# A change to a kernel

A Trainium2 kernel in raw Bass. Each change is traced through the code before it is run; then its result is given, and at the end why.

## The inputs

From the reference program:

~~~python
D_MODEL = 2048
BATCH = 1
SEQ = 256
DEPTH = 1
GRID_W = 64
CTX_LEN = 256
N_MIXERS = 3
N_MOD = 6
MLP_HIDDEN = 4 * D_MODEL
NORM_EPS = 1e-6
FNET_GROUPS = 8
FNET_GROUP_DIM = D_MODEL // FNET_GROUPS
HGRN_EXPAND = 128
HGRN_HEADS = D_MODEL // HGRN_EXPAND
HGRN_DK = HGRN_EXPAND
HGRN_DV = D_MODEL // HGRN_HEADS
HGRN_F = HGRN_HEADS * HGRN_DK
HGRN_CHUNK = 16
DIFF_HEAD_DIM = 128
DIFF_HEADS = D_MODEL // (2 * DIFF_HEAD_DIM)
DIFF_V_DIM = 2 * DIFF_HEAD_DIM
Q_BLOCK = 128
ROPE_BASE = 10000.0
F32 = jnp.float32
CHUNK = 64
HEAD_DIM = 128
N_HEADS_SB = 8
N_HEADS_FOX = 8
W_SB = N_HEADS_SB * HEAD_DIM
W_FOX = N_HEADS_FOX * HEAD_DIM
MIX_WIDTH = W_SB + W_FOX
IN_COLS = 3 * W_SB + 3 * W_FOX + N_HEADS_FOX
D_FF = 4 * D_MODEL
EPS = 1e-6
_drawn_inputs = setup_inputs
def setup_inputs(seed=0):
    out = dict(first_inputs(seed))
    for name, value in second_inputs(seed + 1).items():
        if name != "x":
            out[name + "_2"] = value
    return out
def setup_inputs(seed=0):
    import zlib
    import numpy as np
    out = dict(_drawn_inputs(seed))
    spreads = {}
    factors = {'b_mod': 3.573}
    for name, (base, spread) in spreads.items():
        noise = np.random.default_rng([zlib.crc32(name.encode()), seed]).standard_normal(out[name].shape)
        drawn = base * np.exp(spread * noise) if base else spread * noise
        out[name] = __import__('jax').numpy.asarray(drawn.astype(out[name].dtype))
    for name, factor in factors.items():
        out[name] = (out[name] * factor).astype(out[name].dtype)
    return out
~~~

## The kernel

This version passes the check below. Parts that the changes do not touch are left out, as marked.

~~~python
from collections import defaultdict
from contextlib import ExitStack, contextmanager
import numpy as np
import concourse.bass as bass
from concourse import mybir
P = 128
SEQ = 256
D = 2048
TT = SEQ // P
KT = D // P
CW = 512
NC = D // CW
HALVES = KT // 2
LEAD = 4
RAW = 4
QUARTERS = 4
HD = 128
HEADS = 8
GH = 4
GROUPS = 4
EPS = 1e-6
GROUP_DIM = 256
FG = D // GROUP_DIM
MASKED = -1e30
C_ID, C_GE, C_LE, C_ONE, C_SB, C_FOX = 0, 128, 256, 384, 512, 896
# ... lines 26 to 36 stand in the diff
SLOTS = {5: (("z", 0),), 7: (("z", 1), ("mid", 0)), 10: (("z", 2), ("mid", 1), ("out", 0)),
         13: (("z", 3), ("mid", 2), ("out", 1)), 15: (("mid", 3), ("out", 2)), 18: (("out", 3),),
         21: (("turn", 0),), 23: (("turn", 1),)}
# ... lines 40 to 45 left out
class Tally:
# ... lines 47 to 49 left out
    def at(self, name, d=0):
        v = self.c[name] + d
        per = self.per.get(name, 0)
# ... lines 53 to 58 stand in the diff
        return v if self.q is None or per == 0 else self.q * per + (v - self.start * per)
    @contextmanager
    def loop(self, eng, start, stop, **per):
        before = dict(self.c)
        with eng.Fori(start, stop) as q:
            self.q, self.start, self.per = q, start, per
            yield q
        self.q, self.start, self.per = None, 0, {}
        for name in set(self.c) | set(per):
            one = self.c[name] - before.get(name, 0)
            assert one == per.get(name, 0), (name, one)
            self.c[name] = before.get(name, 0) + one * (stop - start)
def in_column(g, r):
    kind, part = divmod(g, 2)
    return kind * 3 * HEADS * HD + r * HEADS * HD + part * CW
def program(nc, x, c_in, w_mod, b_mod, norm_g, w_mlp_in, w_mlp_out, fnet_w, g_attn, w_in, b_f,
# ... lines 75 to 81 left out
    with ctx:
        def sb(name, shape, dtype=f32):
            return ctx.enter_context(nc.sbuf_tensor(name, shape, dtype))
        def sem(name):
            return ctx.enter_context(nc.semaphore(name))
        raw = sb("raw", [P, RAW, 4 * CW])
# ... lines 88 to 95 left out
        scr = sb("scr", [P, 2 * D])
# ... lines 97 to 101 left out
        cols = sb("cols", [P, V_ALL])
        silu_t = sb("silu_t", [P, 2 * KT])
        silu_c = sb("silu_c", [P, KT])
        mcol = sb("mcol", [P, 4 * KT])
        scale1 = sb("scale1", [P, KT])
        scale2 = sb("scale2", [P, KT])
        shift1 = sb("shift1", [P, KT])
# ... lines 109 to 126 left out
        ps = ctx.enter_context(nc.psum_tensor("ps", [P, 8, CW], f32))
        def lin(n):
            return ps[:, 2 * (n % 2):2 * (n % 2) + 2, :]
        def side(b):
            return ps[:, 4 + b, :]
        ident = cst[:, C_ID:C_ID + P]
# ... lines 133 to 139 stand in the diff
                return grow[:, g * D // 2:(g + 1) * D // 2].rearrange("p (d n) -> p d n", d=2)
            return acc[:, :, (g - 2) * CW:(g - 1) * CW]
        gated_last = scr[:, 0:TT * CW].rearrange("p (t n) -> p t n", t=TT)
        relu = scr[:, 0:TT * CW].rearrange("p (t n) -> p t n", t=TT)
        hidden = scr[:, TT * CW:2 * TT * CW].rearrange("p (t n) -> p t n", t=TT)
        tables = extra[:, :].rearrange("p (t n) -> p t n", t=2)
# ... lines 146 to 150 left out
        heads = scr[:, TT * CW:2 * TT * CW].rearrange("p (t n) -> p t n", t=TT)
        normed = scr[:, 2 * TT * CW:3 * TT * CW].rearrange("p (t n) -> p t n", t=TT)
        sel = scr[0:HEADS, 3 * TT * CW:4 * TT * CW].rearrange("p (h n) -> p h n", h=HEADS)
        zs = extra[:, 0:768].rearrange("p (b n) -> p b n", b=2)
# ... lines 155 to 161 stand in the diff
        x_in, cst_in, dft_in, vec_in = sem("x_in"), sem("cst_in"), sem("dft_in"), sem("vec_in")
# ... lines 163 to 169 stand in the diff
        part_summed, part_read, part_cols = sem("part_summed"), sem("part_read"), sem("part_cols")
        squared = sem("squared")
        ms_ready, sd_ready, rstd_ready = sem("ms_ready"), sem("sd_ready"), sem("rstd_ready")
        yn_ready, rstd_q_ready = sem("yn_ready"), sem("rstd_q_ready")
        seq_done, seq_taken = sem("seq_done"), sem("seq_taken")
        scaled, dft_done = sem("scaled"), sem("dft_done")
        dft_high, dft_low = sem("dft_high"), sem("dft_low")
# ... lines 177 to 200 left out
        @block.sync
        def _(eng):
# ... lines 203 to 210 stand in the diff
                eng.dma_start(dst, src).then_inc(raw_loaded[slot], 16)
                t.add("raw")
# ... lines 213 to 239 stand in the diff
                    chunk(w1, j * 4 * P, q * D + step * CW)
                else:
# ... lines 242 to 247 stand in the diff
                        mlp_chunk(w_mlp_in, w_mlp_out, q, pos + 2)
# ... lines 249 to 255 stand in the diff
                for j in range(2):
                    if q < QUARTERS - 1:
                        chunk(w_mlp_in, j * 4 * P, (q + 1) * D)
# ... lines 259 to 276 left out
            for part in range(2):
                piece = slice(part * D // 2, (part + 1) * D // 2)
                for tt, ready in ((1, final_second), (0, final_first)):
                    eng.wait_ge(ready, part + 1)
                    eng.dma_start(outv[:, tt, piece], acc[:, tt, piece]).then_inc(out_done, 16)
            eng.wait_ge(out_done, 16 * 4)
        @block.gpsimd
# ... lines 284 to 293 stand in the diff
            eng.wait_ge(x_updated, TT * NC)
            eng.dma_start(grow[:, :], norm_g[3:4, :].broadcast_to([P, D])).then_inc(grow_in, 16)
# ... lines 296 to 303 left out
            eng.wait_ge(mod_read, 6)
# ... lines 305 to 307 left out
            eng.dma_start(grow[:, :], g_final.broadcast_to([P, D])).then_inc(grow_in, 16)
        @block.tensor
        def _(eng):
            t = Tally()
            def half(n, hh, high, low):
                slot = t.c["half"] % LEAD
                if t.c["half"] % 2 == 0:
                    t.add("chunk")
# ... lines 316 to 322 stand in the diff
                        wh = w_high[:, slot, kk * CW:(kk + 1) * CW]
                        wl = w_low[:, slot, kk * CW:(kk + 1) * CW]
                        ah = high[:, k, tt * P:(tt + 1) * P]
                        al = low[:, k, tt * P:(tt + 1) * P]
                        dst = lin(n)[:, tt, :]
                        eng.matmul(dst, ah, wh, start=(k == 0), stop=False)
                        eng.matmul(dst, ah, wl, start=False, stop=False)
# ... lines 330 to 352 stand in the diff
                for j in range(NC):
                    last = eng.matmul(side(j), ones, mod_acc(v)[:, j * CW:(j + 1) * CW], start=True, stop=True)
                last.then_inc(mod_read, 1)
                t.add("mod_cols")
# ... lines 357 to 360 left out
            def norm_turn(first, stop):
                for i in range(first, stop):
                    j, tt = divmod(i, TT)
                    t.add("norm")
                    eng.wait_ge(xn_ready, t.c["norm"])
                    turn(ps[:, TURN_BANKS[i], :], acc[:, tt, j * CW:(j + 1) * CW]).then_inc(n_posed, 1)
# ... lines 367 to 385 left out
            def mlp(start, stop, mods=(), mods_read=0):
# ... lines 387 to 394 left out
                with t.loop(eng, start, stop, half=64, chunk=32, raw=32 + len(mods), summed=NC, up=NC, t=2 * NC):
                    for c in range(NC):
                        if c < 2:
                            eng.wait_ge(summed, t.at("summed", c - 1))
                        else:
                            eng.wait_ge(up_taken, t.at("up", -1))
                        step(c, c, h_high, h_low, h_ready if c == 0 else lambda hh: None)
                        t.add("up")
                    for c in range(NC):
                        if c < 2:
                            eng.wait_ge(up_taken, t.at("up", c - 1))
                        else:
                            eng.wait_ge(summed, t.at("summed", -1))
                        def hidden_ready(hh):
                            if c == 0 and hh % 2 == 0:
                                eng.wait_ge(t_low, t.at("t", hh + 2 - 2 * NC) if hh < 6 else t.at("t", 0))
                        step(NC + c, c, u_high, u_low, hidden_ready)
                        t.add("summed")
            eng.wait_ge(vec_in, 16 * 8)
# ... lines 414 to 421 stand in the diff
                    for tt in range(TT):
# ... lines 423 to 442 stand in the diff
                        eng.matmul(dst, tables[:, d, e * P:(e + 1) * P], seq_dft(g)[:, d, 0:SEQ],
                                   start=(d == 0), stop=False)
# ... lines 445 to 470 stand in the diff
                    eng.wait_ge(part_cols, i - 3)
# ... lines 472 to 479 stand in the diff
                for i in range(first, stop):
                    eng.wait_ge(x_updated, TT * NC + i + 1)
                    plain_turn(i, i + 1)
            turn_updated(0, 4)
            def forget_logits():
                eng.wait_ge(f_low, 1)
                for k in range(KT):
                    piece = slice(k * HEADS, (k + 1) * HEADS)
# ... lines 488 to 498 left out
            def forget_sums():
# ... lines 500 to 504 left out
                col = side(3)[:, SEQ:SEQ + 2 * HEADS]
# ... lines 506 to 508 left out
            def scores(g, i):
# ... lines 510 to 514 left out
                bank = side(1)
# ... lines 516 to 530 left out
            def middle(g, i):
# ... lines 532 to 535 left out
                bank = side(2)
# ... lines 537 to 630 left out
        def _(eng):
            t = Tally()
            def link(ins):
                ins.then_inc(act_link, 1)
                t.add("link")
                eng.wait_ge(act_link, t.at("link", 0))
# ... lines 637 to 665 left out
            def scale_turned(i, scale, shift):
# ... lines 667 to 671 left out
                for b in range(4):
# ... lines 673 to 677 left out
                    else:
                        last = eng.activation(dst, src, ACT.Identity, scale=scale[:, k:k + 1],
                                              bias=shift[:, k:k + 1])
# ... lines 681 to 723 left out
            eng.dma_start(extra[:, :].rearrange("p (t n) -> p t n", t=TT), dft.rearrange("(t p) n -> p t n", p=P))\
               .then_inc(dft_in, 16)
            eng.wait_ge(vec_ready, 1)
            eng.activation(silu_t[:, 0:KT], cols[:, V_C:V_C + KT], ACT.Exp, scale=-1.0).then_inc(silu_exp, 1)
# ... lines 728 to 733 left out
            for tt in range(TT):
                eng.activation(acc[:, tt, :], xs[:, tt, :], ACT.Copy, scale=rstd[:, tt:tt + 1])\
                   .then_inc(yn_ready, 1)
            for g in range(SEQ_AHEAD):
                eng.wait_ge(seq_done, g + 1 if g < SEQ_AHEAD - 1 else g + 2)
                for d in range(2):
# ... lines 740 to 747 stand in the diff
                for d in range(2):
                    k = 2 * g + d
# ... lines 750 to 773 stand in the diff
                if y < NC * HALVES - LEAD:
                    fnet_high()
                if y % HALVES == 7:
# ... lines 777 to 783 stand in the diff
            eng.wait_ge(mod_cols, 4)
            for i in range(TT * NC):
                if i % 2 == 0:
                    eng.wait_ge(part_cols, i // 2 + 1) if i < 6 else eng.wait_ge(mod_cols, 5)
# ... lines 788 to 798 left out
            def take_qkv(n):
# ... lines 800 to 802 left out
                if r < 2:
# ... lines 804 to 807 left out
                    dst, scale = stage, rstd_q if r == 0 else rstd
                else:
                    if g >= 2:
                        eng.wait_ge(o_ready, GH * (g - 1))
                    dst, scale = vv[:, g % 2, :, :], rstd
# ... lines 813 to 823 left out
            def score_logs(g, i):
# ... lines 825 to 832 left out
                else:
                    eng.wait_ge(mid_in, n + 1)
                    for tt, (a, b) in enumerate(((0, P), (P, 384))):
                        last = eng.activation(e[:, a:b], z[:, a:b], ACT.Exp,
                                              bias=negmax[:, tt * GH + i:tt * GH + i + 1],
# ... lines 838 to 905 left out
            for part in range(2):
                piece = acc[:, 0, part * D // 2:(part + 1) * D // 2]
                eng.activation(piece, piece, ACT.Copy, scale=rstd[:, 0:1]).then_inc(final_first, 1)
        @block.vector
        def _(eng):
            t = Tally()
            def link(ins):
                ins.then_inc(vec_link, 1)
                t.add("link")
                eng.wait_ge(vec_link, t.at("link", 0))
            def low_part():
                h = t.c["low"]
                slot = t.c["raw"] % RAW
                piece = slice((h % 2) * 2 * CW, (h % 2 + 1) * 2 * CW)
                eng.wait_ge(high_ready, t.at("low", 1))
                eng.tensor_tensor(w_low[:, h % LEAD, :], raw[:, slot, piece], w_high[:, h % LEAD, :].bitcast(f32),
                                  ALU.subtract).then_inc(raw_used if h % 2 else low_first, 1)
                t.add("low")
                if h % 2:
                    t.add("raw")
            def mod_tile(v, kk):
# ... lines 927 to 948 stand in the diff
                for j in range(NC):
                    piece = grow[:, j * CW:(j + 1) * CW]
                    ins = eng.tensor_tensor(piece, side(j), piece, ALU.mult)
                return ins
            def mean_square():
# ... lines 954 to 956 left out
                eng.tensor_scalar(ms[:, :], ms[:, :], 1.0 / D, EPS, ALU.mult, ALU.add).then_inc(ms_ready, 1)
            def invert():
                eng.wait_ge(sd_ready, t.c["root"])
                eng.reciprocal(rstd[:, :], sd[:, :]).then_inc(rstd_ready, 1)
                eng.wait_ge(rstd_ready, t.c["root"])
            def gate(c, dst=None):
                if dst is None:
                    eng.wait_ge(squared, t.c["squared"])
                else:
                    eng.wait_ge(summed, t.c["summed"])
                piece = acc[:, :, c * CW:(c + 1) * CW]
                row = grow[:, c * CW:(c + 1) * CW].unsqueeze(1).to_broadcast([P, TT, CW])
                eng.tensor_tensor(piece if dst is None else dst, piece, row, ALU.mult).then_inc(gated, 1)
                t.add("gated")
            def update(i, last=None):
                j, tt = divmod(i, TT)
                src = acc[:, tt, j * CW:(j + 1) * CW] if last is None or j < NC - 1 else last[:, tt, :]
                piece = xs[:, tt, j * CW:(j + 1) * CW]
                if i == 0:
                    eng.wait_ge(gated, t.c["gated"])
                eng.scalar_tensor_tensor(out=piece, in0=src, scalar=rstd[:, tt:tt + 1],
                                         in1=piece, op0=ALU.mult, op1=ALU.add).then_inc(x_updated, 1)
                t.add("squared")
                t.add("updated")
            def normalize(i):
                j, tt = divmod(i, TT)
                piece = slice(j * CW, (j + 1) * CW)
                if i == 0 and t.c["updated"]:
                    eng.wait_ge(x_updated, t.c["updated"])
                eng.tensor_scalar(acc[:, tt, piece], xs[:, tt, piece], rstd[:, tt:tt + 1], None, ALU.mult)\
                   .then_inc(xn_ready, 1)
            def split_h(i):
                j, tt = divmod(i, TT)
                t.add("norm")
                src = turned[:, i % 2, :].rearrange("p (b n) -> p b n", b=4)
                high = h_high[:, 4 * j:4 * j + 4, tt * P:(tt + 1) * P]
# ... lines 993 to 997 left out
            def add_step(target, n, c):
                eng.wait_ge(half_used, t.at("done", 0))
                piece = (acc if target is None else target)[:, :, c * CW:(c + 1) * CW]
                if target is None:
                    eng.tensor_copy(piece, lin(n)).then_inc(summed, 1)
                else:
                    eng.tensor_tensor(piece, lin(n), piece, ALU.add).then_inc(summed, 1)
                t.add("summed")
                t.add("squared", TT)
            def gain(c):
                eng.wait_ge(summed, t.at("summed", 0))
# ... lines 1009 to 1011 left out
            def mlp_body(target, q=0, mods=(), ahead=True, after=None, last=None):
                for y in range(64):
                    if y % HALVES == 7:
                        t.add("done", 8)
                        if y // HALVES >= NC:
                            add_step(target, y // HALVES, y // HALVES - NC)
                    if y == 63 and last is not None:
                        last()
# ... lines 1020 to 1026 stand in the diff
                        t.add("t")
                        eng.wait_ge(t_high, t.at("t", 0))
                        high = u_high[:, 4 * (c - 1):4 * c, tt * P:(tt + 1) * P]
                        eng.tensor_tensor(u_low[:, 4 * (c - 1):4 * c, tt * P:(tt + 1) * P],
                                          side(0).rearrange("p (b n) -> p b n", b=4), high.bitcast(f32),
                                          ALU.subtract).then_inc(t_low, 1)
                    if after is not None and hh == 1 and c > NC:
                        after(c - 1 - NC)
            eng.wait_ge(vec_turned, 1)
            eng.tensor_copy(cols[:, :], side(0)[:, 0:V_ALL]).then_inc(vec_ready, 1)
            eng.wait_ge(silu_exp, 1)
# ... lines 1038 to 1140 stand in the diff
                split_h(i)
                if i % 2:
                    low_part()
            eng.wait_ge(acc_init[5], 16)
            eng.wait_ge(acc_zero, 1)
# ... lines 1146 to 1152 stand in the diff
            mlp_body(acc, after=gate, last=lambda: gate(NC - 1, gated_last))
            mean_square()
            invert()
# ... lines 1156 to 1172 left out
            def forget_logit():
                eng.wait_ge(f_turned, 1)
                for tt in range(TT):
                    s = slice(tt * HEADS, (tt + 1) * HEADS)
                    last = eng.scalar_tensor_tensor(out=fl[:, s], in0=side(3)[:, s], scalar=rstd[:, tt:tt + 1],
# ... lines 1178 to 1187 left out
            def turned_qk(n, tt):
# ... lines 1189 to 1191 left out
                dst = (qT, kT)[r][:, g % 2, :, tt * P:(tt + 1) * P]
                eng.tensor_copy(dst, side(0).rearrange("p (h n) -> p h n", h=GH)).then_inc(a_turned, 1)
            def mask_scores(g, i):
# ... lines 1195 to 1204 left out
                for tt, (a, b) in enumerate(((0, P), (P, 384))):
                    last = eng.scalar_tensor_tensor(
# ... lines 1207 to 1334 left out
def kernel(x, c, ctx, c_ctx, w_mod, b_mod, norm_g, w_mlp_in, w_mlp_out, fnet_w_out, hgrn_w_in, hgrn_lb,
# ... lines 1336 to 1350 left out
    for name, a in given:
        arrays[f"in_{name}"] = a
        args.append(nc.dram_tensor(f"in_{name}", a.shape, mybir.dt.from_np(a.dtype), kind="ExternalInput").ap())
    args.append(nc.dram_tensor("out_x", (SEQ, D), mybir.dt.float32, kind="ExternalOutput").ap())
# ... lines 1355 to 1357 left out
~~~

## The check

Each version is built for the chip and then run in the instruction-level simulator with its race detector on. The run must end, and the outputs must be finite and agree with the reference within bounds. A version can fail by a data race, a semaphore race, a deadlock, NaN or inf, wrong values, a read of memory that it has not written, or a refusal by the build. The simulator fills memory that was never written with NaN and refuses most reads of bytes that still belong to an earlier tile.

## Change 1, to the kernel above

~~~diff
--- before.py
+++ after.py
@@ -26,11 +26,32 @@
 C_ALL = 1280
 V_C, V_G0, V_G2, V_GA, V_GM, V_GO = (KT * i for i in range(6))
 V_ALL = 6 * KT
-GATE_AHEAD = 15
-FNET_AFTER = range(2, 14)
 SEQ_AHEAD = 5
-GATE_ROWS = 10
-SHIFT_AT = GATE_AHEAD + len(FNET_AFTER) - KT
+GATE_ROWS = 9
+SC1, SH1, G1, SH2, SC2, G2, FNET = range(7)
+MOD_COLUMNS = (1, 0, 2, 3, 4, 5)
+EARLY_SHIFT = (1, 3, 6, 10, 14)
+BEHIND_CHUNK = (1, 1, 2, 1)
+FRONT = []
+for n in range(2 * KT):
+    early = sum(e < n for e in EARLY_SHIFT)
+    if n in EARLY_SHIFT:
+        FRONT.append((SH1, early))
+    elif n - early < KT:
+        FRONT.append((SC1, n - early))
+    else:
+        FRONT.append((SH1, n - KT))
+LATER = [(unit, kk) for unit in (G1, SH2, SC2) for kk in range(KT)]
+FRONT += [LATER.pop(0) for _ in range(2)]
+for ch in range(4 * NC):
+    FRONT.append((FNET, ch))
+    FRONT += [LATER.pop(0) for _ in range(BEHIND_CHUNK[ch % 4])]
+FRONT += LATER
+AT = {piece: n for n, piece in enumerate(FRONT)}
+ON_PE = sorted([AT[SH1, kk] for kk in range(len(EARLY_SHIFT))] + [AT[SH2, kk] for kk in (3, 5, 9, 12, 14)] +
+               [AT[SC2, kk] for kk in (0, 2, 4, 6, 8, 10, 12, 15)])
+SCALE_BANKS = (6, 7, 2, 3)
+SHIFT_BANK = 5
 MOD_AFTER = (2, 5, 8, 11, 14, 18, 22, 26)
 MOD_LOOPS = KT // len(MOD_AFTER)
 TURN_BANKS = (0, 1, 4, 5, 6, 7, 2, 3)
@@ -53,6 +74,9 @@
         return v if self.q is None or per == 0 else self.q * per + (v - self.start * per)
     def add(self, name, k=1):
         self.c[name] += k
+    def used(self, d=0):
+        n = self.c["raw"] + d
+        return self.at("raw", d - sum(p < n for p in ON_PE))
     def arrived(self):
         v = 16 * (self.c["raw"] // RAW + 1)
         per = 16 * (self.per.get("raw", 0) // RAW)
@@ -133,7 +157,7 @@
         ones = cst[:, C_ONE:C_ONE + P]
         h_high, h_low = h_both[:, :, 0, :], h_both[:, :, 1, :]
         def mod_acc(v):
-            return scr[:, 0:D] if v in (1, 3) else scr[:, D:2 * D]
+            return scr[:, 0:D] if v % 2 == 0 else scr[:, D:2 * D]
         def seq_dft(g):
             g %= SEQ_AHEAD
             if g < 2:
@@ -155,7 +179,7 @@
         ew = extra[:, 768:1536].rearrange("p (b n) -> p b n", b=2)
         negc = sb("negc", [HEADS, SEQ])
         raw_loaded = [sem(f"raw_loaded{i}") for i in range(RAW)]
-        raw_used = sem("raw_used")
+        raw_used, raw_used_pe = sem("raw_used"), sem("raw_used_pe")
         high_ready = sem("high_ready")
         low_first = sem("low_first")
         half_used = sem("half_used")
@@ -163,7 +187,8 @@
         grow_in, mask_in, sel_in = sem("grow_in"), sem("mask_in"), sem("sel_in")
         vec_turned, vec_ready = sem("vec_turned"), sem("vec_ready")
         act_link, vec_link, pool_link = sem("act_link"), sem("vec_link"), sem("pool_link")
-        silu_exp = sem("silu_exp")
+        silu_exp, silu_ready = sem("silu_exp"), sem("silu_ready")
+        shift_turned, shift_added = sem("shift_turned"), sem("shift_added")
         acc_init = [sem(f"acc_init{v}") for v in range(6)]
         mod_read = sem("mod_read")
         mod_cols = sem("mod_cols")
@@ -203,8 +228,11 @@
             t = Tally()
             def load(src, shape=None):
                 slot = t.c["raw"] % RAW
-                if t.c["raw"] >= RAW or t.q is not None:
-                    eng.wait_ge(raw_used, t.at("raw", 1 - RAW))
+                before = t.c["raw"] - RAW
+                if before in ON_PE:
+                    eng.wait_ge(raw_used_pe, ON_PE.index(before) + 1)
+                elif before >= 0 or t.q is not None:
+                    eng.wait_ge(raw_used, t.used(1 - RAW))
                 dst = raw[:, slot, :]
                 if shape is not None:
                     dst = dst.rearrange("p (k n) -> p k n", k=4)
@@ -213,27 +241,15 @@
             def chunk(w, row, col):
                 load(w[bass.ds(row, 4 * P), bass.ds(col, CW)].rearrange("(k p) n -> p k n", p=P), 4)
             def mod_tile(unit, kk):
-                load(w_mod[bass.ds(kk * P, P), unit * D:(unit + 1) * D])
-            for i in range(RAW):
-                if i == 2:
+                column = MOD_COLUMNS[unit] * D
+                load(w_mod[bass.ds(kk * P, P), column:column + D])
+            for n, (unit, k) in enumerate(FRONT):
+                if n == 2:
                     eng.wait_ge(vec_in, 16 * 8)
-                mod_tile(0, i)
-            for unit in range(2):
-                with t.loop(eng, 1 if unit == 0 else 0, KT // RAW, raw=RAW) as q:
-                    for i in range(RAW):
-                        mod_tile(unit, q * RAW + i)
-            for kk in range(GATE_AHEAD):
-                mod_tile(2, kk)
-            behind = [(2, kk) for kk in range(GATE_AHEAD, KT)] + [(3, kk) for kk in range(SHIFT_AT)]
-            for ch in range(4 * NC):
-                chunk(fnet_w, ch % 4 * 4 * P, ch // 4 * CW)
-                if ch in FNET_AFTER:
-                    mod_tile(*behind[ch - FNET_AFTER[0]])
-            for kk in range(SHIFT_AT, KT):
-                mod_tile(3, kk)
-            with t.loop(eng, 0, KT // RAW, raw=RAW) as q:
-                for i in range(RAW):
-                    mod_tile(4, q * RAW + i)
+                if unit == FNET:
+                    chunk(fnet_w, k % 4 * 4 * P, k // 4 * CW)
+                else:
+                    mod_tile(unit, k)
             def mlp_chunk(w1, w2, q, ch):
                 step, j = divmod(ch, 4)
                 if step < NC:
@@ -242,6 +258,7 @@
                     chunk(w2, q * D + j * 4 * P, (step - NC) * CW)
             chunk(w_mlp_in, 0, 0)
             chunk(w_mlp_in, 4 * P, 0)
+            eng.wait_ge(raw_used_pe, len(ON_PE))
             with t.loop(eng, 0, MOD_LOOPS, raw=32 + len(MOD_AFTER)) as q:
                 for pos in range(32):
                     if pos < 30:
@@ -249,7 +266,7 @@
                     else:
                         chunk(w_mlp_in, (pos - 30) * 4 * P, (q + 1) * D)
                     if pos in MOD_AFTER:
-                        mod_tile(5, q * len(MOD_AFTER) + MOD_AFTER.index(pos))
+                        mod_tile(G2, q * len(MOD_AFTER) + MOD_AFTER.index(pos))
             for q in range(MOD_LOOPS, QUARTERS):
                 for ch in range(2, 32):
                     mlp_chunk(w_mlp_in, w_mlp_out, q, ch)
@@ -284,10 +301,11 @@
         def _(eng):
             for v in range(6):
                 if v >= 2:
-                    eng.wait_ge(mod_read, v if v == 5 else v - 1)
+                    eng.wait_ge(mod_read, v - 1)
                 eng.memset(mod_acc(v), 0.0).then_inc(pool_link, 1)
                 eng.wait_ge(pool_link, v + 1)
-                eng.dma_start(mod_acc(v)[0:1, :], b_mod[0:1, v * D:(v + 1) * D]).then_inc(acc_init[v], 16)
+                eng.dma_start(mod_acc(v)[0:1, :], b_mod[0:1, MOD_COLUMNS[v] * D:(MOD_COLUMNS[v] + 1) * D])\
+                   .then_inc(acc_init[v], 16)
                 if v == 3:
                     eng.wait_ge(dft_done, FG)
                     eng.dma_start(grow[:, :], norm_g[1:2, :].broadcast_to([P, D])).then_inc(grow_in, 16)
@@ -316,7 +334,7 @@
                     eng.wait_ge(low_first, t.at("chunk", 0))
                 else:
                     t.add("raw")
-                    eng.wait_ge(raw_used, t.at("raw", 0))
+                    eng.wait_ge(raw_used, t.used())
                 for tt in range(TT):
                     for kk in range(2):
                         k = 2 * hh + kk
@@ -330,23 +348,49 @@
                         last = eng.matmul(dst, al, wh, start=False, stop=(k == KT - 1))
                 last.then_inc(half_used, 1)
                 t.add("half")
-            def sum_partitions_to_columns(v, place):
-                if place:
-                    eng.wait_ge(mod_cols, t.c["mod_cols"])
+            def last_read(unit, kk=KT - 1):
+                t.c["raw"] = AT[unit, kk] + 1
+                eng.wait_ge(raw_used, t.used())
+            def column_step(dst, weights, column, start, stop):
+                return eng.matmul(dst, weights, column, start=start, stop=stop, skip_group_check=True)
+            def mod_tile(unit, kk, bank):
+                n = AT[unit, kk]
+                eng.wait_ge(raw_loaded[n % RAW], 16 * (n // RAW + 1))
                 for j in range(KT):
-                    last = eng.matmul(ps[:, 3, place * KT + j:place * KT + j + 1],
-                                      mod_acc(v)[:, j * P:(j + 1) * P], ones[:, 0:1], start=True, stop=True)
+                    at = bank if unit != SC2 else SCALE_BANKS[j // 4]
+                    first = n == min(p for p in ON_PE if FRONT[p][0] == unit)
+                    last = column_step(ps[:, at, j:j + 1], raw[:, n % RAW, j * P:(j + 1) * P],
+                                       silu_c[:, kk:kk + 1], first and j % (4 if unit == SC2 else KT) == 0, False)
+                last.then_inc(raw_used_pe, 1)
+            def sum_partitions_to_columns(v, bank, started):
+                for j in range(KT):
+                    last = column_step(ps[:, bank, j:j + 1], mod_acc(v)[:, j * P:(j + 1) * P], ones[:, 0:1],
+                                       not started, True)
                 last.then_inc(mod_read, 1)
                 t.add("mod_cols")
+            def turn_shift():
+                eng.wait_ge(mod_cols, 2)
+                for e in range(2):
+                    dst = ps[:, 3, 2 * KT + e * FG:2 * KT + (e + 1) * FG]
+                    for d in range(2):
+                        last = eng.matmul(dst, tables[:, d, e * P:(e + 1) * P],
+                                          shift1[:, :].rearrange("p (g d) -> p d g", d=2)[:, d, :],
+                                          start=(d == 0), stop=(d == 1))
+                last.then_inc(shift_turned, 1)
             def sum_scale_2_by_quarters():
+                last_read(SC2, KT - 2)
+                n = AT[SC2, KT - 1]
+                eng.wait_ge(raw_loaded[n % RAW], 16 * (n // RAW + 1))
                 for part in range(4):
-                    if part < 3:
-                        eng.wait_ge(part_summed, part + 1)
-                    else:
-                        eng.wait_ge(raw_used, t.c["raw"])
-                    for j in range(4 * part, 4 * part + 4):
-                        last = eng.matmul(ps[:, TURN_BANKS[4 + part], j:j + 1],
-                                          mod_acc(4)[:, j * P:(j + 1) * P], ones[:, 0:1], start=True, stop=True)
+                    columns = range(4 * part, 4 * part + 4)
+                    for j in columns:
+                        last = column_step(ps[:, SCALE_BANKS[part], j:j + 1], raw[:, n % RAW, j * P:(j + 1) * P],
+                                           silu_c[:, KT - 1:KT], False, False)
+                    if part == 3:
+                        last.then_inc(raw_used_pe, 1)
+                    for j in columns:
+                        last = column_step(ps[:, SCALE_BANKS[part], j:j + 1], mod_acc(SC2)[:, j * P:(j + 1) * P],
+                                           ones[:, 0:1], False, True)
                     last.then_inc(part_read if part < 3 else mod_read, 1)
                 t.add("mod_cols")
             def sum_partitions_to_rows(v):
@@ -414,8 +458,6 @@
             eng.transpose(side(0)[:, 0:V_ALL], junk[0:V_ALL, 0:P], cst[0:V_ALL, C_ID:C_ID + V_ALL])\
                .then_inc(vec_turned, 1)
             eng.wait_ge(cst_in, 16)
-            eng.wait_ge(yn_ready, TT)
-            eng.wait_ge(dft_in, 16)
             def over_sequence(g):
                 for d in range(2):
                     k = 2 * g + d
@@ -423,20 +465,29 @@
                         last = eng.matmul(side(2 * (g % 2) + d), acc[:, tt, k * P:(k + 1) * P],
                                           tables[:, tt, 0:2 * SEQ], start=(tt == 0), stop=(tt == 1))
                 last.then_inc(seq_done, 1)
+            eng.wait_ge(silu_ready, 1)
+            for kk in range(3):
+                mod_tile(SH1, kk, 1)
             for g in range(SEQ_AHEAD + 2):
+                if g == 0:
+                    eng.wait_ge(yn_ready, TT)
+                    eng.wait_ge(dft_in, 16)
                 if g >= 2:
                     eng.wait_ge(seq_taken, g - 1)
                 over_sequence(g)
-            for v in range(2):
-                t.add("raw", KT)
-                eng.wait_ge(raw_used, t.c["raw"])
-                sum_partitions_to_columns(v, v)
+                if g in (1, 4):
+                    mod_tile(SH1, 3 if g == 1 else 4, 1)
+            last_read(SC1)
+            sum_partitions_to_columns(SC1, 3, False)
             for g in range(FG):
                 eng.wait_ge(scaled, g + 1)
                 if g == FG - 3:
                     over_sequence(FG - 1)
                 if g >= 2:
                     eng.wait_ge(dft_low, g - 1)
+                if g == FG - 1:
+                    last_read(SH1)
+                    sum_partitions_to_columns(SH1, 1, True)
                 for e in range(2):
                     dst = lin(g)[:, 0, e * SEQ:(e + 1) * SEQ]
                     for d in range(2):
@@ -445,26 +496,39 @@
                         last = eng.matmul(dst, tables[:, d, 2 * SEQ + e * P:2 * SEQ + (e + 1) * P],
                                           seq_dft(g)[:, d, SEQ:2 * SEQ], start=False, stop=(d == 1))
                 last.then_inc(dft_done, 1)
+            turn_shift()
             eng.wait_ge(dft_low, FG)
-            t.add("raw", GATE_AHEAD)
+            eng.wait_ge(shift_added, 1)
             for c in range(NC):
                 if c >= 2:
                     eng.wait_ge(summed, c - 1)
                 for hh in range(HALVES):
+                    ch = 4 * c + hh // 2
+                    if hh % 2 == 0:
+                        t.c["raw"] = AT[FNET, ch]
                     half(c, hh, h_high, h_low)
-                    ch = 4 * c + hh // 2
-                    if hh % 2 and ch in FNET_AFTER:
-                        t.add("raw")
                     if hh % 2 and ch == GATE_ROWS:
-                        sum_partitions_to_rows(2)
+                        last_read(G1)
+                        sum_partitions_to_rows(G1)
+                    if hh % 2 and ch in (12, 13):
+                        if ch == 12:
+                            eng.wait_ge(mod_cols, 3)
+                        mod_tile(SH2, 3 if ch == 12 else 5, SHIFT_BANK)
                 t.add("summed")
-            t.add("raw", KT - SHIFT_AT)
-            eng.wait_ge(raw_used, t.c["raw"])
+            for kk in (9, 12, 14):
+                mod_tile(SH2, kk, SHIFT_BANK)
             eng.wait_ge(summed, NC)
-            sum_partitions_to_columns(3, 2)
-            norm_turn(0, 4)
+            mod_tile(SC2, 0, None)
+            last_read(SH2)
+            sum_partitions_to_columns(SH2, SHIFT_BANK, True)
+            for kk in (2, 4, 6):
+                mod_tile(SC2, kk, None)
+            norm_turn(0, 3)
+            mod_tile(SC2, 8, None)
             eng.wait_ge(mod_cols, 4)
-            t.add("raw", KT)
+            norm_turn(3, 4)
+            for kk in (10, 12):
+                mod_tile(SC2, kk, None)
             sum_scale_2_by_quarters()
             for i in range(4, 8):
                 if i < 7:
@@ -472,8 +536,9 @@
                 else:
                     eng.wait_ge(mod_cols, 5)
                 norm_turn(i, i + 1)
+            t.c["raw"] = len(FRONT)
             mlp(0, MOD_LOOPS, MOD_AFTER)
-            sum_partitions_to_rows(5)
+            sum_partitions_to_rows(G2)
             mlp(MOD_LOOPS, QUARTERS, mods_read=6)
             t.add("stage", TT * NC)
             def turn_updated(first, stop):
@@ -740,8 +805,8 @@
                     last = eng.activation(seq_dft(g)[:, d, :], side(2 * (g % 2) + d), ACT.Copy)
                 last.then_inc(seq_taken, 1)
             eng.wait_ge(seq_taken, SEQ_AHEAD)
-            eng.wait_ge(mod_cols, 2)
-            def scale_and_shift(g):
+            eng.wait_ge(mod_cols, 1)
+            def scale_groups(g):
                 if g >= SEQ_AHEAD:
                     eng.wait_ge(seq_done, g + 1)
                     eng.wait_ge(dft_done, g - SEQ_AHEAD + 1)
@@ -750,24 +815,18 @@
                     dst = seq_dft(g)[:, d, :]
                     ins = eng.activation(dst, dst if g < SEQ_AHEAD else side(2 * (g % 2) + d), ACT.Copy,
                                          scale=scale1[:, k:k + 1])
-                link(ins)
-                for d in range(2):
-                    k = 2 * g + d
-                    at0 = seq_dft(g)[:, d, 0:1]
-                    last = eng.activation(at0, at0, ACT.Identity, bias=shift1[:, k:k + 1])
-                last.then_inc(scaled, 1)
-            scale_and_shift(0)
+                ins.then_inc(scaled, 1)
+            scale_groups(0)
             for g in range(FG):
                 if g + 1 < FG:
-                    scale_and_shift(g + 1)
+                    scale_groups(g + 1)
                 eng.wait_ge(dft_done, g + 1)
                 eng.activation(h_high[:, 2 * g:2 * g + 2, :],
                                lin(g)[:, 0, :].rearrange("p (e s) -> p e s", e=2), ACT.Copy).then_inc(dft_high, 1)
-            t.add("raw", 2 * KT + GATE_AHEAD)
             def fnet_high():
+                if t.c["high"] % 2 == 0:
+                    t.c["raw"] = AT[FNET, t.c["high"] // 2]
                 high_part()
-                if t.c["high"] % 2 == 0 and t.c["high"] // 2 - 1 in FNET_AFTER:
-                    t.add("raw")
             for _ in range(LEAD):
                 fnet_high()
             for y in range(NC * HALVES):
@@ -777,7 +836,7 @@
                     t.add("done", 8)
                     t.add("summed")
                     step_squares(acc, y // HALVES, t.c["summed"])
-            t.add("raw", KT - SHIFT_AT + KT)
+            t.c["raw"] = len(FRONT)
             root()
             residual_squares()
             root()
@@ -927,22 +986,32 @@
                 slot = t.c["raw"] % RAW
                 eng.wait_ge(raw_loaded[slot], t.arrived())
                 if t.c["raw"]:
-                    eng.wait_ge(raw_used, t.at("raw", 0))
+                    eng.wait_ge(raw_used, t.used())
                 eng.scalar_tensor_tensor(out=mod_acc(v), in0=raw[:, slot, :], scalar=silu_c[:, bass.ds(kk, 1)],
                                          in1=mod_acc(v), op0=ALU.mult, op1=ALU.add).then_inc(raw_used, 1)
                 t.add("raw")
-            def mod_columns(v, place):
+            def mod_columns(v, bank):
                 eng.wait_ge(mod_read, v + 1)
-                col = mcol[:, place * KT:(place + 1) * KT]
-                src = ps[:, 3, place * KT:(place + 1) * KT]
-                if place == 0:
-                    link(eng.tensor_copy(col, src))
-                    eng.tensor_scalar(shift1[:, :], col, float(SEQ), None, ALU.mult).then_inc(mod_cols, 1)
-                elif place == 2:
-                    eng.tensor_copy(col, src).then_inc(mod_cols, 1)
-                else:
+                src = ps[:, bank, 0:KT]
+                if v == SC1:
                     eng.scalar_tensor_tensor(out=scale1[:, :], in0=src, scalar=1.0, in1=cols[:, V_G0:V_G0 + KT],
                                              op0=ALU.add, op1=ALU.mult).then_inc(mod_cols, 1)
+                elif v == SH1:
+                    eng.tensor_scalar(shift1[:, :], src, float(SEQ), None, ALU.mult).then_inc(mod_cols, 1)
+                else:
+                    eng.tensor_copy(mcol[:, 2 * KT:3 * KT], src).then_inc(mod_cols, 1)
+            def add_shift():
+                col0, sum0 = mcol[:, 0:KT], mcol[:, KT:2 * KT]
+                added = ps[:, 3, 2 * KT:2 * KT + 2 * FG].rearrange("p (e g) -> p g e", e=2)
+                eng.wait_ge(dft_high, FG)
+                eng.wait_ge(dft_low, FG)
+                link(eng.tensor_tensor(col0, h_high[:, :, 0].bitcast(f32), h_low[:, :, 0].bitcast(f32), ALU.add))
+                eng.wait_ge(shift_turned, 1)
+                link(eng.tensor_tensor(sum0.rearrange("p (g e) -> p g e", e=2), added,
+                                       col0.rearrange("p (g e) -> p g e", e=2), ALU.add))
+                link(eng.tensor_copy(h_high[:, :, 0], sum0))
+                eng.tensor_tensor(h_low[:, :, 0], sum0, h_high[:, :, 0].bitcast(f32), ALU.subtract)\
+                   .then_inc(shift_added, 1)
             def mod_rows(v, loads):
                 eng.wait_ge(mod_read, v + 1)
                 eng.wait_ge(grow_in, 16 * loads)
@@ -1020,7 +1089,7 @@
                     if y < 60 or ahead:
                         low_part()
                         if t.c["low"] % 2 == 0 and (y // 2) in mods:
-                            mod_tile(5, q * len(mods) + mods.index(y // 2))
+                            mod_tile(G2, q * len(mods) + mods.index(y // 2))
                     c, hh = divmod(y, HALVES)
                     if 1 <= c <= NC and hh in (1, 3):
                         tt = hh // 2
@@ -1038,103 +1107,85 @@
             eng.wait_ge(vec_ready, 1)
             link(eng.tensor_scalar(silu_t[:, KT:2 * KT], silu_t[:, 0:KT], 1.0, None, ALU.add))
             link(eng.reciprocal(silu_t[:, 0:KT], silu_t[:, KT:2 * KT]))
-            link(eng.tensor_tensor(silu_c[:, :], silu_t[:, 0:KT], cols[:, V_C:V_C + KT], ALU.mult))
-            eng.wait_ge(acc_init[0], 16)
-            for i in range(2 * RAW):
-                mod_tile(0, i)
-                if i == 2 * RAW - 2:
+            eng.tensor_tensor(silu_c[:, :], silu_t[:, 0:KT], cols[:, V_C:V_C + KT], ALU.mult).then_inc(silu_ready, 1)
+            eng.wait_ge(silu_ready, 1)
+            def front_tile(n):
+                unit, kk = FRONT[n]
+                if n in ON_PE:
+                    return
+                if all(p in ON_PE for p in range(n) if FRONT[p][0] == unit):
+                    eng.wait_ge(acc_init[unit], 16)
+                t.c["raw"] = n
+                mod_tile(unit, kk)
+            for n in range(AT[FNET, 0]):
+                front_tile(n)
+                if n == 4:
                     t.add("squared", TT * NC)
                     mean_square()
-            invert()
-            with t.loop(eng, 2, KT // RAW, raw=RAW) as q:
-                for i in range(RAW):
-                    mod_tile(0, q * RAW + i)
-            eng.wait_ge(acc_init[1], 16)
-            for i in range(2 * RAW):
-                mod_tile(1, i)
-                if i == 2 * RAW - 1:
-                    mod_columns(0, 0)
-            with t.loop(eng, 2, KT // RAW, raw=RAW) as q:
-                for i in range(RAW):
-                    mod_tile(1, q * RAW + i)
-            eng.wait_ge(acc_init[2], 16)
-            for i in range(GATE_AHEAD):
-                mod_tile(2, i)
-                if i == 2:
-                    mod_columns(1, 1)
-                g = i - (GATE_AHEAD - FG)
-                if g >= 0:
+                elif n == 5:
+                    invert()
+                elif n == AT[SC1, KT - 1] + 1:
+                    mod_columns(SC1, 3)
+                g = n - (AT[FNET, 0] - FG - 1)
+                if 0 <= g < FG:
                     eng.wait_ge(dft_high, g + 1)
                     eng.tensor_tensor(h_low[:, 2 * g:2 * g + 2, :],
                                       lin(g)[:, 0, :].rearrange("p (e s) -> p e s", e=2),
                                       h_high[:, 2 * g:2 * g + 2, :].bitcast(f32), ALU.subtract).then_inc(dft_low, 1)
-            behind = [(2, kk) for kk in range(GATE_AHEAD, KT)] + [(3, kk) for kk in range(KT)]
-            def next_tile():
-                v, kk = behind.pop(0)
-                if kk == 0:
-                    eng.wait_ge(acc_init[v], 16)
-                if (v, kk) == (4, KT - 1):
-                    last_scale_tile()
-                else:
-                    mod_tile(v, kk)
-            for y in range(-LEAD, NC * HALVES):
-                if y < NC * HALVES - LEAD:
-                    low_part()
-                    ch = t.c["low"] // 2 - 1
-                    if t.c["low"] % 2 == 0 and ch in FNET_AFTER:
-                        next_tile()
-                elif y < NC * HALVES - 1:
-                    next_tile()
-                if y < 0:
-                    continue
-                c, hh = divmod(y, HALVES)
-                if hh == 7:
+                if n == AT[SH1, KT - 1] + 1:
+                    mod_columns(SH1, 1)
+            add_shift()
+            def mod_behind(ch):
+                for n in range(AT[FNET, ch] + 1, AT[FNET, ch + 1] if ch < 4 * NC - 1 else AT[SH2, 6]):
+                    front_tile(n)
+            for ch in range(4 * NC):
+                t.c["raw"] = AT[FNET, ch]
+                low_part()
+                low_part()
+                if ch == GATE_ROWS + 4:
+                    gate(1)
+                if ch >= 5 and ch % 4 == 1:
                     t.add("done", 8)
-                    add_step(None, c, c)
-                if y == 2 * GATE_ROWS + 3:
-                    mod_rows(2, 1).then_inc(mod_cols, 1)
+                    add_step(None, ch // 4 - 1, ch // 4 - 1)
+                if ch == GATE_ROWS + 3:
+                    mod_rows(G1, 1).then_inc(mod_cols, 1)
                     eng.wait_ge(mod_cols, 3)
-                elif y == 2 * GATE_ROWS + 5:
                     gate(0)
-                elif y == 2 * GATE_ROWS + 7:
-                    gate(1)
-            def last_scale_tile():
-                slot = t.c["raw"] % RAW
-                eng.wait_ge(raw_loaded[slot], t.arrived())
-                eng.wait_ge(raw_used, t.c["raw"])
-                for part in range(4):
-                    piece = slice(part * CW, (part + 1) * CW)
-                    sums = mod_acc(4)[:, piece]
-                    eng.scalar_tensor_tensor(out=sums, in0=raw[:, slot, piece], scalar=silu_c[:, KT - 1:KT],
-                                             in1=sums, op0=ALU.mult, op1=ALU.add)\
-                       .then_inc(part_summed if part < 3 else raw_used, 1)
-                t.add("raw")
-            behind += [(4, kk) for kk in range(KT)]
-            left = len(behind)
-            for i in range(left):
-                next_tile()
-                if i == 0:
+                mod_behind(ch)
+            for n in range(AT[SH2, 6], len(FRONT)):
+                front_tile(n)
+                behind = n - AT[SH2, 6]
+                if behind == 1:
                     gate(NC - 2)
-                elif i == 1:
+                elif behind == 4:
+                    t.add("done", 8)
+                    add_step(None, NC - 1, NC - 1)
+                elif behind == 5:
                     gate(NC - 1)
                     mean_square()
-                elif i == 2:
+                elif behind == 7:
                     invert()
-                elif 3 <= i < 11:
-                    update(i - 3)
-                elif i == 12:
+                    for i in range(2):
+                        update(i)
+                elif behind == 9:
+                    for i in range(2, 5):
+                        update(i)
+                elif behind == 11:
+                    for i in range(5, 8):
+                        update(i)
+                elif behind == 13:
                     mean_square()
-                elif i == 13:
-                    invert()
-                if 13 <= i < 17:
-                    for piece in range(TT):
-                        normalize(TT * (i - 13) + piece)
-                if i == left - KT + 1:
-                    mod_columns(3, 2)
+                    mod_columns(SH2, SHIFT_BANK)
+                elif behind in (15, 17):
+                    if behind == 15:
+                        invert()
+                    for i in range(4 * (behind // 17), 4 * (behind // 17) + 4):
+                        normalize(i)
+            t.c["raw"] = len(FRONT)
             for part in range(4):
                 piece = slice(part * KT // 4, (part + 1) * KT // 4)
                 eng.wait_ge(part_read, part + 1) if part < 3 else eng.wait_ge(mod_read, 5)
-                eng.scalar_tensor_tensor(out=scale2[:, piece], in0=ps[:, TURN_BANKS[4 + part], piece], scalar=1.0,
+                eng.scalar_tensor_tensor(out=scale2[:, piece], in0=ps[:, SCALE_BANKS[part], piece], scalar=1.0,
                                          in1=cols[:, V_G2:V_G2 + KT][:, piece], op0=ALU.add, op1=ALU.mult)\
                    .then_inc(part_cols if part < 3 else mod_cols, 1)
             for i in range(TT * NC):
@@ -1146,7 +1197,7 @@
             with t.loop(eng, 0, MOD_LOOPS, low=64, raw=32 + len(MOD_AFTER), t=2 * NC, done=64, squared=TT * NC,
                         summed=NC) as q:
                 mlp_body(acc, q, MOD_AFTER)
-            mod_rows(5, 2).then_inc(mod_cols, 1)
+            mod_rows(G2, 2).then_inc(mod_cols, 1)
             for q in range(MOD_LOOPS, QUARTERS - 1):
                 mlp_body(acc)
             eng.wait_ge(mod_cols, 6)
~~~

### Trace

1. Inventory, in diff order.
 - Constants: FRONT fixes the load order of 96 pieces; ON_PE lists tiles the tensor engine consumes; SCALE_BANKS and SHIFT_BANK name PSUM banks.
 - `used()` converts a load index into a `raw_used` count. `mod_acc` alternates scr halves by parity.
 - New semaphores: raw_used_pe, silu_ready, shift_turned, shift_added.
 - Sync: loads follow FRONT, with slot waits on raw_used or raw_used_pe. GpSimd: permuted b_mod columns, wait `mod_read, v - 1`.
 - Tensor: `mod_tile`, `last_read`, `turn_shift`, quarter sums, and a new order.
 - Scalar: the shift leaves `scale_groups`; raw counters are set from AT.
 - Vector: `front_tile`, `add_shift`, rescheduled gates, updates and normalizes.

2. FRONT by hand. SH1 0..4 sit at 1, 3, 6, 10, 14; SC1 15 at 20; SH1 5..15 at 21..31; G1 0,1 at 32,33; FNET 0 at 34. Each four chunks take nine places: FNET 4 at 43, 8 at 52, 12 at 61, 15 at 68. G1 15 is at 58; SH2 3, 5, 6, 15 at 66, 69, 70, 79; SC2 0..15 at 80..95. ON_PE is therefore 1,3,6,10,14,66,69,73,76,78,80,82,84,86,88,90,92,95: 18 entries. The tensor engine calls its tiles in exactly that order, so `ON_PE.index(before) + 1` is the right count.

3. Slot waits. Load 10 has before=6, so raw_used_pe is 3. Load 20 waits `used(-3)`: 17 minus 5, or 12, which is the vector's count through load 16. `last_read(SC1)` gives 21-5=16; `last_read(SH2)` gives 80-10=70; `last_read(SC2, 14)` gives 95-17=78. All agree with one increment per vector tile or per chunk.

4. Does the dynamic MLP loop lose a wait? Loads 96 and 97 precede it. At pos 1 the Python counter is 99 and before=95 is in ON_PE, so every trip waits only `raw_used_pe` 18. On the second trip this is load 139, replacing load 135 in slot 3. No direct wait covers load 135. The preceding load, pos 0, waits 95-17=78 on trip 0, and `at` adds 40, giving 118 on trip 1. After load m≥96 is consumed, raw_used is m+1-18, so 118 means m=135. The wait just before it already covers load 135, and sync issues in order. Pos 2 onward subtracts 18 and is exact. The extra strictness cannot stall, since load 135's consumers do not need load 138.

5. Early PSUM. SH1 accumulates in bank 1 while the Fourier products use `lin(g)[:, 0, :]`, banks 0 and 2, and sequence products use 4..7. SC1 sums and `turn_shift` use bank 3. In SH1 only tile 1 with j=0 has start; that clears the bank's bits, the other columns overwrite, and later tiles add. This follows the Trainium skill's PSUM page: start clears bits over the 2 KiB bank, and an unset bit means overwrite. `sum_partitions_to_columns(SH1, 1, True)` adds the vector's partial sum. Vector reads bank 1 after mod_read 2; halves reuse banks 0..3 only after `shift_added`.

6. Early order. The tensor engine takes tile 6 before `yn_ready`; load 6 needs vector tile 2, which precedes mean_square at n=4. Tile 10 needs vector tile 5, issued before invert. At n=21 the vector waits mod_read 1, which needs raw_used 16 (tile 20 done) and seq_taken 5, which scalar supplies without mod_cols. At g=7 the tensor engine waits tile 31; vector issues it before waiting dft_high 7, and dft_high 7 needs only dft_done 7. No cycle exists. At n=32 `acc_init[2]` needs mod_read 1, already given.

7. Shift algebra and hazards. The removed bias touched position 0 of the first SEQ half, so its image is the sum over d of tables[d,e] transposed times shift1[2g+d]. `turn_shift` forms that, and `p (e g) -> p g e` matches h columns 2g+e. `add_shift` waits dft_high 8 and dft_low 8, links each dependent step, and tensor waits shift_added. `scaled` now increments on the scaling itself. Nothing remains unordered there.

8. Middle section. At ch 9 the tensor engine waits tile 58. Vector must pass chunk 10, halves 20 and 21, with four half slots; these need halves 16 and 17 finished, which is so. At ch 12 tensor waits mod_cols 3; vector reaches mod_rows after halves 24, 25, needing half_used 22. Tile 66 needs load 62 consumed, in mod_behind(12), after `gate(0)`; that gate waits squared 12, which scalar reaches at y=15. Tile 69 needs chunk 14's low parts, which need half 25 done; it has been issued. Scalar's y=23 squares need summed 3, given at ch 13 when half_used is 24. All move.

9. Banks there. SHIFT_BANK 5 and banks 4, 6, 7 hold G1 rows until mod_cols 3, which precedes SH2 tile 3. SC2 tile 0 writes banks 6, 7, 2, 3; banks 2 and 3 were read by add_step(3), closed by `summed` NC. norm_turn(0,3) takes banks 0, 1, 4; index 3 takes bank 5 only after mod_cols 4. SC2 starts once in each of four banks, and later tiles add.

10. Tail. Tile 78 needs load 74, processed just before add_step(3). Vector tile 79 depends on load 75, then mean_square, invert and updates with scalar's help; load 77, ahead of it in sync's queue, needs tensor's tile 73, which tensor takes after its halves and before it waits for `summed` NC. Normalize at n=85 needs load 81 consumed; norm_turn follows, then tile 88, whose load queue needs 83. Tile 92 needs 87. The quarters wait 94, then read 95 directly.

11. scr halves. SC1, G1, SC2 share the first, SH1, SH2, G2 the second; `mod_read >= v - 1` is precisely the predecessor's read (v=4 waits G1's 3, v=5 waits SH2's 4). `front_tile` waits acc_init at the first vector tile of each unit, 21 for SH1 and 81 for SC2. relu reuses the first half only downstream of tensor's later MLP products. silu_c is guarded by silu_ready on both engines.

12. Weighing. The riskiest new access is load 139 into slot 3; the preceding load's wait through `t.used(1 - RAW)`, 118, closes it. The next is PSUM bank 5, closed by `eng.wait_ge(mod_cols, 3)`. What remains uncertain lies in left-out lines, such as other uses of raw_used counts. The forecast is a pass.

Verdict before the run: it passes the check (chance of passing: 80 in 100).

### Result

The version passed the check. It also gave the right result on a Trainium2 chip.

## Why change 1 passed

A near version deadlocked:

~~~text
DeadlockException: Deadlock detected!
simulate(): machine quiescent with 18 timeline(s) still parked — deadlock:
  core 0 I-10122: parked on SemWait { wait: SyncWait { sync_type: semaphore, id: 101, ant_name: Some("raw_loaded1"), wait_mode: sem_ge_imm, wait_value: Some(32), wait_reg: None }, receive_overhead_ns: 11 }
  core 0 I-1228: parked on SemWait { wait: SyncWait { sync_type: semaphore, id: 131, ant_name: Some("mod_read"), wait_mode: sem_ge_imm, wait_value: Some(1), wait_reg: None }, receive_overhead_ns: 35 }
[cut]
~~~

From that version to this one:

~~~diff
--- before.py
+++ after.py
@@ -459,6 +459,4 @@
                .then_inc(vec_turned, 1)
             eng.wait_ge(cst_in, 16)
-            eng.wait_ge(yn_ready, TT)
-            eng.wait_ge(dft_in, 16)
             def over_sequence(g):
                 for d in range(2):
~~~

The fragile place is the start of the tensor queue. Load 5 goes into slot 1 over load 1, and `before in ON_PE` makes sync wait for `raw_used_pe` 1, which only the tensor engine's tile 1 gives. Vector calls `invert()` only after `front_tile(5)`, and scalar's `yn_ready` follows from `rstd`. So the tensor engine must take tile 1 before it waits for `yn_ready`. Here it does: the three `mod_tile(SH1, kk, 1)` come first, after `silu_ready`, and `eng.wait_ge(yn_ready, TT)` stands under `if g == 0`. Tile 6 needs load 6, whose wait asks only for vector tiles 0 and 2, before the mean square.

The near version kept the two removed waits ahead of these tiles. That closes a ring: tile 1 behind `yn_ready`, load 5 behind tile 1, vector tile 5 behind load 5, `invert()` behind tile 5, `yn_ready` behind `invert()`. The message fits: `raw_loaded1` at 32 is load 5 (16 × 2), likely vector's wait. `mod_read` at 1 is likely GpSimd's initialisation of accumulator 2, a consequence. The tensor engine's own parked wait is cut. The rule, from the code: a queue's wait must not stand ahead of the work that, through other queues, satisfies it.

The trace in hindsight. The deciding step is 6: it says "The tensor engine takes tile 6 before `yn_ready`" and finds no cycle. It follows load 6 to vector tile 2, yet leaves out the tightest link, load 5 needing tile 1 before vector can reach `invert()`. Step 12 ranks load 139 and bank 5 above this place. The recounted numbers hold: 18 entries in `ON_PE`, `raw_used` 12, 16, 70, 78 and 118, and the tile positions. Step 8's `squared` 12 rests partly on the left-out `step_squares`, and step 11's remark on `relu` was not followed through. The pass settles the doubt about left-out `raw_used` counts for the simulated run.

To carry over. When tiles that share a load ring are handed to a second engine, check every wait ahead of that engine's first tile: follow its producer back through the ring's slot waits and see that it needs none of those tiles.
